# A change to a kernel

A Trainium2 kernel in raw Bass. Each change is traced through the code before it is run; then its result is given, and at the end why.

## The inputs

From the reference program:

~~~python
D_MODEL = 1024
BATCH = 1
SEQ = 128
DEPTH = 1
DEC_BATCH = 1
DEC_SEQ = 2048
PAST_LEN = 256
GRID_W = 64
MIX_WIDTH = D_MODEL
POOL_WINDOWS = (2, 4, 8, 16)
POOL_WIDTH = MIX_WIDTH // 4
POOL_GROUP = POOL_WIDTH // len(POOL_WINDOWS)
ATTN_WIDTH = MIX_WIDTH - POOL_WIDTH
N_HEADS = 6
HEAD_DIM = ATTN_WIDTH // (2 * N_HEADS)
V_DIM = 2 * HEAD_DIM
IN_WIDTH = POOL_WIDTH + 3 * ATTN_WIDTH
N_EXPERTS = 16
CAPACITY_FACTOR = 2
D_EXPERT = D_MODEL
ROPE_BASE = 10000.0
EPS = 1e-6
Q_BLOCK = 128
kernel_name = "hybrid_pool_diffattn_ec_moe_diffusion_step"
_drawn_inputs = setup_inputs
def setup_inputs(seed: int = 0) -> dict:
    key = jax.random.key(seed)
    ks = jax.random.split(key, 32)
    f32 = jnp.float32
    nrm = lambda k, shape, s: jax.random.normal(k, shape, f32) * s
    D = D_MODEL
    return {
        "x_prompt": nrm(ks[0], (BATCH, SEQ, D), 1.0),
        "x_sample": nrm(ks[1], (DEC_BATCH, DEC_SEQ, D), 1.0),
        "cache_k": nrm(ks[2], (DEC_BATCH, DEPTH, PAST_LEN, N_HEADS, 2, HEAD_DIM), 1.0),
        "cache_v": nrm(ks[3], (DEC_BATCH, DEPTH, PAST_LEN, N_HEADS, V_DIM), 1.0),
        "c": nrm(ks[4], (DEC_BATCH, D), 1.0),
        "c_ctx": nrm(ks[5], (D,), 1.0),
        "norm1_g": 1.0 + nrm(ks[6], (DEPTH, D), 0.02),
        "norm2_g": 1.0 + nrm(ks[7], (DEPTH, D), 0.02),
        "w_ada": nrm(ks[8], (DEPTH, D, 6 * D), 0.5 * D ** -0.5),
        "b_ada": nrm(ks[9], (DEPTH, 6 * D), 0.02),
        "w_in": nrm(ks[10], (DEPTH, D, IN_WIDTH), D ** -0.5),
        "q_norm_g": 1.0 + nrm(ks[11], (DEPTH, HEAD_DIM), 0.02),
        "k_norm_g": 1.0 + nrm(ks[12], (DEPTH, HEAD_DIM), 0.02),
        "lambda_q1": nrm(ks[13], (DEPTH, HEAD_DIM), 0.1),
        "lambda_k1": nrm(ks[14], (DEPTH, HEAD_DIM), 0.1),
        "lambda_q2": nrm(ks[15], (DEPTH, HEAD_DIM), 0.1),
        "lambda_k2": nrm(ks[16], (DEPTH, HEAD_DIM), 0.1),
        "subln_g": 1.0 + nrm(ks[17], (DEPTH, V_DIM), 0.02),
        "w_pool": nrm(ks[18], (DEPTH, len(POOL_WINDOWS), POOL_GROUP, POOL_GROUP), POOL_GROUP ** -0.5),
        "pool_scale": 1.0 + nrm(ks[19], (DEPTH, POOL_WIDTH), 0.1),
        "w_out": nrm(ks[20], (DEPTH, MIX_WIDTH, D), MIX_WIDTH ** -0.5),
        "w_router": nrm(ks[21], (DEPTH, D, N_EXPERTS), D ** -0.5),
        "w_gate": nrm(ks[22], (DEPTH, N_EXPERTS, D, D_EXPERT), D ** -0.5),
        "w_up": nrm(ks[23], (DEPTH, N_EXPERTS, D, D_EXPERT), D ** -0.5),
        "w_down": nrm(ks[24], (DEPTH, N_EXPERTS, D_EXPERT, D), D_EXPERT ** -0.5),
    }
def setup_inputs(seed=0):
    import zlib
    import numpy as np
    out = dict(_drawn_inputs(seed))
    spreads = {}
    factors = {'cache_k': 6.348,
     'cache_v': 5.296,
     'norm1_g': 2.875,
     'norm2_g': 8.0,
     'q_norm_g': 8.0,
     'k_norm_g': 3.16,
     'lambda_q1': 8.0,
     'lambda_k1': 8.0,
     'lambda_q2': 8.0,
     'lambda_k2': 8.0,
     'subln_g': 8.0,
     'pool_scale': 4.328}
    for name, (base, spread) in spreads.items():
        noise = np.random.default_rng([zlib.crc32(name.encode()), seed]).standard_normal(out[name].shape)
        drawn = base * np.exp(spread * noise) if base else spread * noise
        out[name] = __import__('jax').numpy.asarray(drawn.astype(out[name].dtype))
    for name, factor in factors.items():
        out[name] = (out[name] * factor).astype(out[name].dtype)
    return out
~~~

## The kernel

This version passes the check below. Parts that the changes do not touch are left out, as marked.

~~~python
from contextlib import ExitStack
import numpy as np
import concourse.bass as bass
from concourse import mybir
F32 = mybir.dt.float32
F32R = mybir.dt.float32r
BF16 = mybir.dt.bfloat16
U32 = mybir.dt.uint32
ALU = mybir.AluOpType
ACT = mybir.ActivationFunctionType
AX = mybir.AxisListType.X
P = 128
D = 1024
KD = D // P
T = 2048
TP = 128
NS = T // P
NT = NS + 1
# ... lines 19 to 28 left out
NE = 16
CAP = 2 * T // NE
CAPP = 2 * TP // NE
SLOTS = CAPP + CAP
PAD = 8
MODS = 6 * D
# ... lines 35 to 47 left out
        self.h, self.j, self.odd, self.first = h, j, odd, first
# ... lines 49 to 73 left out
class Event:
    def __init__(self, sem, per, par=None, sync=None):
        self.sem, self.par, self.sync = sem, par, sync
# ... lines 77 to 84 left out
    def before(self, s):
        if s.j is None:
            return self.start[(s.h, s.i)]
        base = self.start[(s.h, s.first + s.odd)]
        pair = self.per[(s.h, s.first)] + self.per[(s.h, s.first + 1)]
        return base + pair * s.j if pair else base
    def wait(self, eng, s, k=0):
# ... lines 92 to 101 left out
PIECE = KD * 3 * P // PIECES
# ... lines 103 to 107 left out
        for odd in range(2):
# ... lines 109 to 111 left out
def stage_heads(nc, g, io, outs, held):
# ... lines 113 to 115 left out
    TGROUPS = [[0, 1]] + [list(range(b, b + 4)) for b in range(2, BLOCKS, 4)]
# ... lines 117 to 119 left out
    with ExitStack() as ctx:
        def sb(name, shape, dt=F32):
            return ctx.enter_context(nc.sbuf_tensor(name, shape, dt))
        def lent(name, width):
            with nc.sbuf_tensor(name, [P, width], F32) as x:
                return x[:]
        def sem(name):
            sems.append(held.enter_context(nc.semaphore(name)))
            return sems[-1]
# ... lines 129 to 227 left out
        qT_dram = nc.dram_tensor("qT_d", (2, NS, P, 2 * P), F32).ap()
# ... lines 229 to 282 left out
        w_in, w_hi, w_lo = sem("w_in_h"), sem("w_hi"), sem("w_lo")
# ... lines 284 to 317 left out
        def _(sp):
# ... lines 319 to 321 left out
            def load_queries(t, prior):
                if t.front == "sample":
# ... lines 324 to 330 left out
                    turned = qT_dram[(t.h - 1) % 2, bass.ds(t.i, 1)].rearrange("o p c -> (o p) c")
                    sp.dma_start(qT[:, t.par, 0:2 * P].bitcast(F32), turned).then_inc(qT_in[t.par].sem, 16)
                    for a in range(2):
                        sp.dma_start(qT[HD * a:HD * a + HD, t.par, 2 * P:4 * P].bitcast(F32),
                                     turned[HD - HD * a:P - HD * a]).then_inc(qT_in[t.par].sem, 16)
# ... lines 336 to 349 left out
            def load_weights(h, parts=range(3)):
                if h:
                    sp.wait_ge(w_hi, PIECES * h)
# ... lines 353 to 469 left out
            def load_first_halves(s):
# ... lines 471 to 473 left out
                bias = io["b_ada"][0, 2 * D:MODS].rearrange("(i j c) -> j i c", j=4, c=64)
                for j in range(4):
                    for b in range(2):
                        dst = bias2[32 * j + b:32 * j + b + 1].rearrange("p (i c) -> p i c", c=64)
                        sp.dma_start(dst, bias[j:j + 1]).then_inc(mod2_in, 16)
# ... lines 479 to 543 left out
        def _(pe):
# ... lines 545 to 610 left out
            def weighted(s, n):
# ... lines 612 to 619 left out
                for m, b in enumerate(blocks):
                    vals = v[:, head % 2, b, :] if s.back == "sample" else vp[:, head % 2, :]
# ... lines 622 to 633 left out
            def project(s, ks):
                if ks[0] == 0:
# ... lines 636 to 640 left out
                    if s.zero:
                        pe.wait_ge(w_hi, PIECES * (s.h + 1))
# ... lines 643 to 862 left out
        def _(act):
            def copy_turned(s, n):
# ... lines 865 to 870 left out
                nc.scalar.copy(aT[:, n % 2, 0:w_], ps_t[:, n % 2, 0:w_]).then_inc(aT_act.sem, 1)
            def exps(s, c, some=slice(None)):
# ... lines 873 to 875 left out
                for n, (lo, hi) in list(enumerate(groups_of(s)))[some]:
# ... lines 877 to 882 left out
                    nc.scalar.activation(out, src, ACT.Exp, bias=negm[:, s.par, c:c + 1], scale=HD ** -0.5,
                                         accum_out=acc).then_inc(exp_done.sem, 1)
            def squares_kq(s):
                qk_copied.wait(act, s)
                ms_done.wait(act, s)
                for j in range(4):
                    nc.scalar.activation(qk2[:, j, :], qk[:, j, :], ACT.Square,
                                         accum_out=sq4[:, j:j + 1]).then_inc(sq_done.sem, 1)
                sq_done.wait(act, s, 4)
                r4_done.wait(act, s)
                nc.scalar.activation(ms4[:], sq4[:], ACT.Copy, bias=EPS, scale=1.0 / HD).then_inc(ms_done.sem, 1)
            def keep_half(s):
                ada2_done.wait(act, s, 1)
                nc.scalar.copy(mod2[:, bass.ds(64 * s.i, 64)], ps_m[:, 0:64]).then_inc(mod2_done.sem, 1)
            def square_out(s):
                o_done.wait(act, s, 1)
                oms_done.wait(act, s)
                nc.scalar.activation(o_sq[:], o[:], ACT.Square, accum_out=oss[:]).then_inc(o_sq_done.sem, 1)
            def split_kq(s):
                rot_done.wait(act, s, 1)
                kq_ready.wait(act, s)
                nc.scalar.copy(parts[:, :, 0, :].bitcast(F32R), rot[:]).then_inc(hi_done.sem, 1)
            def split_past(s):
# ... lines 906 to 908 left out
                nc.scalar.copy(past_parts[:, :, :, 0, :].bitcast(F32R), past[:]).then_inc(past_hi, 1)
# ... lines 910 to 915 left out
            def copy_projected(s):
# ... lines 917 to 919 left out
                nc.scalar.copy(qk[:].rearrange("p j d -> p (j d)"), projected(s)[:, 0:2 * P]).then_inc(qk_copied.sem, 1)
# ... lines 921 to 927 left out
                nc.scalar.copy(dst, projected(s)[:, 2 * P:3 * P]).then_inc(v_copied.sem, 1)
            def split_piece(s):
                act.wait_ge(w_in, 48 * (s.h + 2))
                qkv_ready.wait(act, Slot(s.h, 1))
                nc.scalar.copy(flat(w[:, (s.h + 1) % 2, 0])[:, bass.ds(PIECE * piece_of(s), PIECE)],
                               w_raw[:].rearrange("p k c n -> p (k c n)")[:, bass.ds(PIECE * piece_of(s), PIECE)]
                               ).then_inc(w_hi, 1)
            def square_rows(t):
# ... lines 936 to 938 left out
                nc.scalar.activation(junk[t >= 3], xt[:, t % 4, :], ACT.Square, accum_out=ss[:, t:t + 1]).then_inc(ss_done, 1)
            def copy_spread(j):
                act.wait_ge(rows_ready, 2 - j)
                for half in range(2):
                    src = (ps_s[:, half * 512:half * 512 + 512], ps_t[:, half, :])[j]
                    nc.scalar.copy(rows_s[:, j, half * 512:half * 512 + 512], src).then_inc(rows_copied, 1)
            def copy_prompt(n):
                j, half = 1 - n // 2, n % 2
                act.wait_ge(rows_p_ready, n + 1)
                nc.scalar.copy(rows_p[:, j, half * 512:half * 512 + 512], ps_m[:]).then_inc(rows_p_copied, 1)
# ... lines 949 to 957 left out
            def copy_pool(t):
# ... lines 959 to 961 left out
                nc.scalar.copy(p_tok[:, t % 2, :], ps_s[:, 2048:2048 + POOL]).then_inc(p_copied, 1)
            def high_pooled(n):
# ... lines 964 to 967 left out
                nc.scalar.activation(cat_of(n)[:, :, 0, :].bitcast(F32R), mixed_at(n).rearrange("p (t c) -> p t c", c=P),
                                     ACT.Copy, scale=pscale[:, n % 2:n % 2 + 1]).then_inc(catp_hi, 1)
            def copy_kq(s):
                kq_ready.wait(act, s, 1)
                qT_saved[s.par].wait(act, s)
                nc.scalar.copy(qT_out[:, s.par, :], ps_t[:, 1, 0:2 * P]).then_inc(kq_copied.sem, 1)
                nc.scalar.copy(kT[:, 0, :, PAST + P * (s.i - 1):PAST + P * s.i],
                               ps_t[:, 1, 2 * P:4 * P].rearrange("p (c n) -> p c n", c=2)).then_inc(kq_copied.sem, 1)
            def copy_pT(s):
# ... lines 977 to 980 left out
                nc.scalar.copy(dst, ps_t[:, 0, 2 * P:4 * P].rearrange("p (f n) -> p f n", f=2)).then_inc(pT_copied, 1)
# ... lines 982 to 985 left out
            def split_rest(h):
                act.wait_ge(w_in, 48 * (h + 1))
                for n in range(PIECES):
                    sl = slice(PIECE * n, PIECE * n + PIECE)
                    nc.scalar.copy(flat(w[:, h % 2, 0])[:, sl], w_raw[:].rearrange("p k c n -> p (k c n)")[:, sl]).then_inc(w_hi, 1)
# ... lines 991 to 1030 left out
            def body(s):
# ... lines 1032 to 1058 left out
                if s.h == H - 1 and s.j is None and s.i == NS - 1:
                    act.wait_ge(blk_zero, 5)
                    nc.scalar.copy(scT_wide[:, :, 0:2], scT[:]).then_inc(c_silu, 1)
# ... lines 1062 to 1076 left out
            nc.scalar.copy(wp[:, 0], wp_raw).then_inc(wp_hi, 1)
# ... lines 1078 to 1091 left out
        def _(pool):
# ... lines 1093 to 1096 left out
            def rotate(s):
# ... lines 1098 to 1105 left out
                nc.gpsimd.tensor_tensor(cosp[:], qkn[:], t[:, 0], ALU.mult).then_inc(cos_done.sem, 1)
                def halves(x, b):
                    return x.rearrange("p j (a b c) -> p (j a) b c", a=2, b=2)[:, :, b, :]
                for b in range(2):
                    nc.gpsimd.tensor_tensor(halves(sinp[:], b), halves(qkn[:], 1 - b), halves(t[:, 1], b),
                                            ALU.mult).then_inc(sin_done.sem, 1)
# ... lines 1112 to 1117 left out
                nc.gpsimd.tensor_tensor(rot[:], cosp[:], sinp[:], ALU.add).then_inc(rot_done.sem, 1)
# ... lines 1119 to 1153 left out
            nc.gpsimd.affine_select(out=g.ident[:], in_=g.ident[:], compare_op=ALU.not_equal, fill=1.0, base=0,
                                    pattern=[[-1, P]], channel_multiplier=1).then_inc(g.consts, 1)
# ... lines 1156 to 1162 left out
            nc.gpsimd.memset(pT[:, :, PAD + T:LP], 0.0).then_inc(pads_zero, 1)
# ... lines 1164 to 1170 left out
        def _(dve):
            def coefficient(s):
# ... lines 1173 to 1175 left out
                nc.vector.tensor_reduce(l[:], sums, AX, ALU.add).then_inc(l_sum.sem, 1)
# ... lines 1177 to 1180 left out
                nc.vector.scalar_tensor_tensor(coef[:], l[:, 0:1], rl[:, 1:2], neglam[:], ALU.mult,
                                               ALU.mult).then_inc(coef_done.sem, 1)
                coef_done.wait(dve, s, 1)
            def mix(s, n):
                if s.back == "sample":
                    lo, hi = TGROUPS[n][0] * P, (TGROUPS[n][-1] + 1) * P
# ... lines 1187 to 1189 left out
                nc.vector.scalar_tensor_tensor(a, b, coef[:], a, ALU.mult, ALU.add).then_inc(mixed.sem, 1)
            def maximum(s, c, n):
                lo, hi = groups_of(s)[n]
# ... lines 1193 to 1195 left out
                nc.vector.tensor_reduce(mx[:, c, n:n + 1], ps_s[:, at:at + hi - lo], AX, ALU.max).then_inc(mx_part.sem, 1)
            def negate(s, c):
# ... lines 1198 to 1202 left out
                nc.vector.tensor_scalar(negm[:, s.par, c:c + 1], mxc[:, c:c + 1], -HD ** -0.5, None,
                                        ALU.mult).then_inc(negm_done.sem, 1)
            def normal_kq(s):
# ... lines 1206 to 1208 left out
                nc.vector.tensor_tensor(qkn[:], qk[:], r4[:].rearrange("p (j o) -> p j o", o=1).broadcast_to([P, 4, HD]),
                                        ALU.mult).then_inc(qkn_done.sem, 1)
# ... lines 1211 to 1230 left out
            def split_piece(s):
                dve.wait_ge(w_hi, PIECES * (s.h + 1) + piece_of(s) + 1)
                sl = bass.ds(PIECE * piece_of(s), PIECE)
                nc.vector.tensor_tensor(flat(w[:, (s.h + 1) % 2, 1])[:, sl],
                                        w_raw[:].rearrange("p k c n -> p (k c n)")[:, sl],
                                        flat(w[:, (s.h + 1) % 2, 0])[:, sl].bitcast(F32), ALU.subtract).then_inc(w_lo, 1)
            def evacuate(s):
# ... lines 1238 to 1240 left out
                nc.vector.tensor_scalar(o[:], ps_m[:, 0:P], rl[:, 0:1], None, ALU.mult).then_inc(o_done.sem, 1)
            def mean_square(s):
                o_sq_done.wait(dve, s, 1)
                orr_done.wait(dve, s)
                nc.vector.tensor_scalar(oms[:], oss[:], 1.0 / P, EPS, ALU.mult, ALU.add).then_inc(oms_done.sem, 1)
            def normal_out(s):
                orr_done.wait(dve, s, 1)
                oT_ready.wait(dve, s)
                nc.vector.tensor_scalar(on[:], o[:], orr[:], None, ALU.mult).then_inc(on_done.sem, 1)
            def split_out(s):
                oT_ready.wait(dve, s, 1)
                cat_saved[s.par].wait(dve, s, 0)
                turned = out_at(s)
                nc.vector.tensor_scalar(cat[:, s.par, 0, :], turned, sg[:], None, ALU.mult).then_inc(o_hi.sem, 1)
# ... lines 1255 to 1258 left out
            def mod_rows(n):
# ... lines 1260 to 1264 left out
                nc.vector.tensor_tensor(mod[:, 512 * n:512 * n + 512], ps_s[:, 512 * n:512 * n + 512],
                                        mod[:, 512 * n:512 * n + 512], ALU.add).then_inc(mod_done, 1)
            def means(t):
                dve.wait_ge(ss_done, t + 1)
                nc.vector.tensor_scalar(ms[:, t:t + 1], ss[:, t:t + 1], 1.0 / D, EPS, ALU.mult, ALU.add).then_inc(msx_done, 1)
            def scale_rows(t):
# ... lines 1271 to 1276 left out
                nc.vector.scalar_tensor_tensor(xt[:, t % 4, :], xt[:, t % 4, :], rinv[:, t:t + 1], rows[:, 0, :], ALU.mult,
                                               ALU.mult).then_inc(xs_done, 1)
                dve.wait_ge(xs_done, 2 * t + 1)
                nc.vector.tensor_tensor(xt[:, t % 4, :], xt[:, t % 4, :], rows[:, 1, :], ALU.add).then_inc(xs_done, 1)
# ... lines 1281 to 1286 left out
            def make_tab(s):
# ... lines 1288 to 1295 left out
                for n in range(2):
                    ins = nc.vector.tensor_tensor(
# ... lines 1298 to 1302 left out
            def linked(ins):
                made[0] += 1
                ins.then_inc(chain, 1)
            def settled():
                dve.wait_ge(chain, made[0])
            def pool_sums(n):
# ... lines 1309 to 1329 left out
                for side, at, wanted in ((0, PAD, t0 in (0, NS)), (1, size, t0 in (NS - 2, NS))):
                    for r, x in ((0, one), (64, two)):
                        if wanted:
                            linked(nc.vector.tensor_tensor(x[r:r + 64, at:at + PAD], x[r:r + 64, at:at + PAD],
                                                           edge[r:r + 64, fc, side, :], ALU.mult))
                settled()
                if 2 <= n < LATE:
                    dve.wait_ge(mix_ready, n - 1)
                for r, x in ((0, one), (64, two)):
                    nc.vector.scalar_tensor_tensor(pooled_of(n)[r:r + 64, :], x[r:r + 64, PAD:PAD + size],
                                                   inv_w[r:r + 64, fc:fc + 1], src[r:r + 64, PAD:PAD + size],
                                                   ALU.mult, ALU.subtract).then_inc(pooled_done, 1)
                dve.wait_ge(pooled_done, 2 * (n + 1))
            def low_pooled(n):
                dve.wait_ge(catp_hi, n + 1)
                nc.vector.scalar_tensor_tensor(cat_of(n)[:, :, 1, :].bitcast(F32R),
                                               mixed_at(n).rearrange("p (t c) -> p t c", c=P),
                                               pscale[:, n % 2:n % 2 + 1], cat_of(n)[:, :, 0, :], ALU.mult,
                                               ALU.subtract).then_inc(catp_lo, 1)
            def split_rest(h):
                for n in range(PIECES):
                    sl = slice(PIECE * n, PIECE * n + PIECE)
                    dve.wait_ge(w_hi, PIECES * h + n + 1)
                    nc.vector.tensor_tensor(flat(w[:, h % 2, 1])[:, sl], w_raw[:].rearrange("p k c n -> p (k c n)")[:, sl],
                                            flat(w[:, h % 2, 0])[:, sl].bitcast(F32), ALU.subtract).then_inc(w_lo, 1)
# ... lines 1355 to 1375 left out
            def add_bias(s):
                dve.wait_ge(mod2_in, 16 * 8)
                mod2_done.wait(dve, s)
                nc.vector.tensor_tensor(mod2, mod2, bias2, ALU.add).then_inc(mod2_done.sem, 1)
# ... lines 1380 to 1476 left out
            nc.vector.tensor_reduce(quarter, g.ident[:].rearrange("p (j c) -> p c j", j=4), AX, ALU.add).then_inc(picked, 1)
            dve.wait_ge(picked, 1)
            for b in range(2):
                nc.vector.tensor_copy(picker[:, b, :], quarter[:, b:b + 1].broadcast_to([P, P])).then_inc(picked, 1)
            dve.wait_ge(b_in, 16)
            nc.vector.tensor_scalar(mod[0:2, D:2 * D], mod[0:2, D:2 * D], 1.0, None, ALU.add).then_inc(picked, 1)
            for n in range(4):
                mod_rows(n)
                if n >= 2:
                    half = slice(512 * n - D, 512 * n - D + 512)
                    dve.wait_ge(g1_in, 16)
                    dve.wait_ge(mod_done, n + 1)
                    nc.vector.tensor_tensor(g1row[:, half], mod[:, 512 * n:512 * n + 512], g1row[:, half],
                                            ALU.mult).then_inc(a_row, 1)
# ... lines 1491 to 1501 left out
            nc.vector.tensor_tensor(lam_prod, pairs[:, :, 0, :], pairs[:, :, 1, :], ALU.mult).then_inc(lam_step, 1)
            dve.wait_ge(lam_step, 1)
            nc.vector.tensor_reduce(lam2[:], lam_prod, AX, ALU.add).then_inc(lam_step, 1)
# ... lines 1505 to 1507 left out
            nc.vector.tensor_scalar(neglam[:], neglam[:], -LAMBDA_INIT, None, ALU.add).then_inc(lam_step, 1)
            nc.vector.tensor_scalar(sg[:], sg_raw[:], 1.0 - LAMBDA_INIT, None, ALU.mult).then_inc(lam_step, 1)
# ... lines 1510 to 1519 left out
def stage_output(nc, g, io, outs, held):
    LOOP_FROM, LOOP_PAIRS = 3, 6
    sems = []
    with ExitStack() as ctx:
        def sb(name, shape, dt=F32):
            return ctx.enter_context(nc.sbuf_tensor(name, shape, dt))
        def sem(name):
            sems.append(held.enter_context(nc.semaphore(name)))
            return sems[-1]
# ... lines 1529 to 1561 left out
        def run_tiles(eng, body):
            for t in range(LOOP_FROM):
                body(t, t % 2, 0, t // 2)
            with eng.Fori(0, LOOP_PAIRS) as j:
                for odd in range(2):
                    t = LOOP_FROM + 2 * j + odd
                    body(t, (LOOP_FROM + odd) % 2, 0, j + (LOOP_FROM + odd) // 2)
# ... lines 1569 to 1668 left out
        def _(dve):
# ... lines 1670 to 1673 left out
            def make_rows(b):
                dve.wait_ge(gate_in if b else rows_in, 16 * 4)
                nc.vector.scalar_tensor_tensor(rows[:, b, 2, :], rows[:, b, 2, :], 1.0, g2[:], ALU.add,
                                               ALU.mult).then_inc(rows_made, 1)
                dve.wait_ge(rows_made, b + 1)
            def softmax(t):
# ... lines 1680 to 1683 left out
                nc.vector.tensor_scalar(nmax[:], lmax[:], -1.0, None, ALU.mult).then_inc(nmax_done, 1)
# ... lines 1685 to 1688 left out
                nc.vector.tensor_scalar(dst, lexp[:], lrec[:], None, ALU.mult).then_inc(aff_done, 1)
            def body(t, par, prompt, before):
# ... lines 1691 to 1696 left out
                for half in range(2):
                    sl = slice(512 * half, 512 * half + 512)
                    nc.vector.tensor_tensor(x1[:, par, sl], ps_y[:, par, half, :], rows[:, prompt, 0, sl],
                                            ALU.mult).then_inc(gated, 1)
                wait_positive(dve, x_in[par], 16 * before + 16)
                wait_positive(dve, gated, 2 * t + 2)
                nc.vector.tensor_tensor(x1[:, par, :], x1[:, par, :], xt[:, par, :], ALU.add).then_inc(x1_done, 1)
# ... lines 1704 to 1708 left out
                nc.vector.tensor_scalar(ms[:, par:par + 1], ss[:, par:par + 1], 1.0 / D, EPS, ALU.mult,
                                        ALU.add).then_inc(ms_done, 1)
# ... lines 1711 to 1713 left out
                nc.vector.scalar_tensor_tensor(h2[:, par, :], x1[:, par, :], rinv[:, par:par + 1],
                                               rows[:, prompt, 2, :], ALU.mult, ALU.mult).then_inc(scaled, 1)
                wait_positive(dve, scaled, t + 1)
                nc.vector.tensor_tensor(h2[:, par, :], h2[:, par, :], rows[:, prompt, 1, :], ALU.add).then_inc(h2_done, 1)
# ... lines 1718 to 1720 left out
        def _(act):
            for k in range(KD):
                act.wait_ge(wraw_in[k], 16)
                nc.scalar.copy(w[:, 0, k, :], w_raw[:, k, :]).then_inc(whi, 1)
            def exponentials(t):
                wait_positive(act, nmax_done, t + 1)
                wait_positive(act, aff_done, t)
                nc.scalar.activation(lexp[:], ps_l[:, 0:NE], ACT.Exp, bias=nmax[:], accum_out=lsum[:]).then_inc(lexp_done, 1)
            def copies(t):
                wait_positive(act, logits_ready, t)
                for half in range(2):
                    wait_positive(act, h2T_ready, 2 * t + half + 1)
                    nc.scalar.copy(h2T[:, 4 * half:4 * half + 4, :],
                                   ps_t[:, half, :].rearrange("p (k c) -> p k c", c=P)).then_inc(h2T_done, 1)
            def body(t, par, prompt, before):
# ... lines 1736 to 1741 left out
                nc.scalar.activation(junk[:], x1[:, par, :], ACT.Square, accum_out=ss[:, par:par + 1]).then_inc(ss_done, 1)
# ... lines 1743 to 1748 left out
                wait_positive(pool, ms_done, t + 1)
                wait_positive(pool, scaled, t - 1)
                nc.gpsimd.tensor_tensor(rinv[:, par:par + 1], ms[:, par:par + 1], g.nhalf[:, 0:1],
                                        ALU.pow).then_inc(rinv_done, 1)
            clear_spent(pool, spent)
            run_tiles(pool, body)
RAW, RING, EARLY = 4, 3, 3
def open_weights(nc, g, ctx):
    g.raw = ctx.enter_context(nc.sbuf_tensor("e_raw", [P, RAW, 2048], F32))
    g.ew = ctx.enter_context(nc.sbuf_tensor("e_w", [P, RING, 2, 2048], F32R))
    g.h2p = ctx.enter_context(nc.sbuf_tensor("h2_prompt", [P, D], F32))
    g.gate2 = ctx.enter_context(nc.sbuf_tensor("gate2", [P, 2, D], F32))
    g.raw_in = [ctx.enter_context(nc.semaphore(f"raw_in{q}")) for q in range(RAW)]
    g.w_hi, g.w_lo, g.h2p_in, g.gate2_in = (
        ctx.enter_context(nc.semaphore(n)) for n in ("e_whi", "e_wlo", "h2p_in", "gate2_in"))
def slab_source(io, e, s):
    name, q = ("w_down", s - 8) if s >= 8 else ("w_gate" if s % 2 == 0 else "w_up", s // 2)
# ... lines 1766 to 1772 stand in the diff
            return ctx.enter_context(nc.sbuf_tensor(name, shape, dt))
        def sem(name):
            sems.append(held.enter_context(nc.semaphore(name)))
            return sems[-1]
        ones = sb("ones", [P, 2, P], BF16)
# ... lines 1778 to 1784 stand in the diff
        same = sb("same", [P, P], BF16)
        lane = sb("lane", [P, P], U32)
        lane2 = sb("lane2", [P, P], U32)
        offset = sb("offset", [P, 2], U32)
        cand = sb("cand", [P, 2], U32)
        bound = sb("bound", [P, 2], U32)
        digit = sb("digit", [P, 2], U32)
        mask = sb("mask", [P, NT, NE], BF16)
        above = sb("above", [P, NT, NE])
        equal = sb("equal", [P, NT, NE], BF16)
        room = sb("room", [P, 2, NE])
        pick = sb("pick", [P, NT, NE])
        sel = sb("sel", [P, NT, NE], BF16)
        rest = sb("rest", [P, NT, NE])
        ps_c = ctx.enter_context(nc.psum_tensor("ps_c", [P, 512], F32))
        ps_r = ctx.enter_context(nc.psum_tensor("ps_r", [P, NS, NE], F32))
        pad_r = ctx.enter_context(nc.psum_tensor("pad_r", [P, 256], F32))
        ps_rp = ctx.enter_context(nc.psum_tensor("ps_rp", [P, 512], F32))
        ps_w = ctx.enter_context(nc.psum_tensor("ps_w", [P, 4, 512], F32))
# ... lines 1804 to 1809 stand in the diff
        block = ctx.enter_context(nc.Block())
        @block.sync
        def _(sp):
            for s in range(RAW):
                sp.dma_start(g.raw[:, s, :].rearrange("p (k n) -> p k n", n=256), slab_source(io, 0, s)
                             ).then_inc(g.raw_in[s], 16)
            sp.dma_start(g.h2p[:], g.h2[NS * P:NT * P, :]).then_inc(g.h2p_in, 16)
            sp.dma_start(g.gate2[:, 0, :], g.mod[0, 5 * D:6 * D].partition_broadcast(P)).then_inc(g.gate2_in, 16)
            sp.dma_start(g.gate2[:, 1, :], g.mod[1, 5 * D:6 * D].partition_broadcast(P)).then_inc(g.gate2_in, 16)
        def over_tiles(x, n):
            return x.rearrange("p (o e) -> p o e", o=1).broadcast_to([P, n, NE])
        @block.vector
        def _(dve):
            made = [0]
            def linked(ins):
                made[0] += 1
                ins.then_inc(step, 1)
            def settled():
                dve.wait_ge(step, made[0])
            linked(nc.vector.memset(caps[:, 0:1], float(CAP)))
            linked(nc.vector.memset(caps[:, 1:2], float(CAPP)))
            linked(nc.vector.memset(cand[:], 0))
            for n in range(2):
                rows = slice(8 * n, 8 * n + 8 + n)
                src = g.aff[:, rows, :].rearrange("p t (o e) -> p t o e", o=1)
                nc.vector.tensor_copy(wide[:, rows], src.broadcast_to([P, 8 + n, STEPS, NE])).then_inc(spread, 1)
            dve.wait_ge(made_lanes, 2)
            linked(nc.vector.tensor_scalar(lane2[:], lane[:], NE - 1, None, ALU.bitwise_and))
            linked(nc.vector.tensor_scalar(offset[:, 1:2], offset[:, 0:1], 4, 3 * (ROUNDS - 1), ALU.logical_shift_right,
# ... lines 1839 to 1870 stand in the diff
            settled()
            linked(nc.vector.tensor_copy(wide[:, 0, :, :].rearrange("p k e -> p (k e)").bitcast(U32), cand[:, 0:1].broadcast_to([P, P])))
            linked(nc.vector.tensor_copy(wide[:, 1, :, :].rearrange("p k e -> p (k e)").bitcast(U32), cand[:, 1:2].broadcast_to([P, P])))
            wide_done = made[0]
            dve.wait_ge(th_ready, 1)
            for n, rows in enumerate((slice(0, NS), slice(NS, NT))):
                th = over_tiles(ps_c[:, P * n + P:P * n + P + NE], rows.stop - rows.start)
                linked(nc.vector.tensor_tensor(mask[:, rows, :], g.aff[:, rows, :], th, ALU.is_gt))
                linked(nc.vector.tensor_tensor(equal[:, rows, :], g.aff[:, rows, :], th, ALU.is_equal))
            settled()
            masks_done = made[0]
            linked(nc.vector.tensor_copy(above[:], mask[:]))
            dve.wait_ge(counted, 1)
            linked(nc.vector.tensor_scalar(room[:].rearrange("p b e -> p (b e)"), ps_c[:, 0:2 * NE], -1.0, float(CAP),
                                           ALU.mult, ALU.add))
            settled()
            dve.wait_ge(ranks, 1)
            linked(nc.vector.tensor_tensor(pick[:, 0:NS, :], ps_r[:], over_tiles(room[:, 0, :], NS), ALU.is_lt))
            linked(nc.vector.tensor_tensor(pick[:, NS, :], ps_rp[:, 0:NE], room[:, 1, :], ALU.is_lt))
            settled()
            linked(nc.vector.tensor_tensor(pick[:], pick[:], equal[:], ALU.mult))
            settled()
            linked(nc.vector.tensor_tensor(sel[:], pick[:], above[:], ALU.add))
            sel_done = made[0]
            settled()
            linked(nc.vector.tensor_copy(g.vals[:, :, :, 2], g.aff[:]))
            settled()
            linked(nc.vector.tensor_tensor(rest[:], g.aff[:], g.vals[:, :, :, 2], ALU.subtract))
            settled()
            linked(nc.vector.tensor_copy(g.vals[:, :, :, 3], rest[:]))
            settled()
            linked(nc.vector.tensor_tensor(g.vals[:, :, :, 4], rest[:], g.vals[:, :, :, 3], ALU.subtract))
            dve.wait_ge(ranks, 2)
            linked(nc.vector.scalar_tensor_tensor(g.place[:, 0:NS, :], ps_r[:], 1.0, sel[:, 0:NS, :], ALU.add, ALU.mult))
            linked(nc.vector.scalar_tensor_tensor(g.place[:, NS, :], ps_rp[:, 0:NE], 1.0, sel[:, NS, :], ALU.add,
                                                  ALU.mult))
            settled()
            g.sel_steps = (wide_done, masks_done, sel_done)
        @block.gpsimd
        def _(pool):
            nc.gpsimd.iota(lane[:], [[1, P]], base=P, channel_multiplier=-1).then_inc(made_lanes, 1)
            nc.gpsimd.iota(offset[:, 0:1], [[0, 1]], base=0, channel_multiplier=1).then_inc(made_lanes, 1)
            for n, value in enumerate((1.0, float(RATIO))):
                nc.gpsimd.memset(ones[:, n, :], value).then_inc(set_up, 1)
            pool.wait_ge(set_up, 2)
# ... lines 1916 to 1930 stand in the diff
                for n in range(4):
                    if n % 2 == 0:
                        pool.wait_ge(step, g.round_steps[2 * s + n // 2])
                    sl = slice(512 * n, 512 * n + 512)
                    nc.gpsimd.tensor_tensor(g.ew[:, s, 1, sl], g.raw[:, s, sl], g.ew[:, s, 0, sl].bitcast(F32),
# ... lines 1936 to 1950 stand in the diff
            def count():
                for t in range(NS):
                    nc.tensor.matmul(ps_c[:, 0:NE], ones[:, 0, :], mask[:, t, :], start=(t == 0), stop=(t == NS - 1))
                return nc.tensor.matmul(ps_c[:, NE:2 * NE], ones[:, 1, :], mask[:, NS, :], start=True, stop=True)
            def turn(n):
                pe.wait_ge(spread, n // 2 + 1 if n < 4 else 2)
                for t in range(4 * n, min(4 * n + 4, NT)):
                    at = (t % 4) * P
                    mm = nc.tensor.transpose(ps_w[:, n, at:at + P] if n < 4 else ps_rp[:, 0:P],
                                             wide[:, t].rearrange("p k e -> p (k e)"), g.ident[:])
                mm.then_inc(turned, 1)
            def rank(m, unit):
                nc.tensor.matmul(ps_r[:], tri[:, 0, :], m[:, 0:NS, :], start=True, stop=False, skip_group_check=True)
                for t in range(NS - 1):
                    later = m[:, t:t + 1, :].broadcast_to([P, NS - 1 - t, NE])
                    nc.tensor.matmul(ps_r[:, t + 1:NS, :], ones[:, 0, :], later, start=False, stop=(t == NS - 2),
                                     skip_group_check=True)
# ... lines 1968 to 1971 left out
            for r in range(ROUNDS):
# ... lines 1973 to 1984 left out
def stage_experts(nc, g, io, outs):
# ... lines 1986 to 1988 left out
    with ExitStack() as ctx:
        def sb(name, shape, dt=F32):
            return ctx.enter_context(nc.sbuf_tensor(name, shape, dt))
        def sem(name):
            sems.append(ctx.enter_context(nc.semaphore(name)))
            return sems[-1]
        raw, w, h2p, gate2 = g.raw, g.ew, g.h2p, g.gate2
        hot = sb("hot", [P, NS, CAP], BF16)
# ... lines 1997 to 2003 left out
        i_next = sb("i_next", [P, 3], U32)
        i_cur = sb("i_cur", [P, 3], U32)
# ... lines 2006 to 2017 left out
        raw_in, w_hi, w_lo, h2p_in, gate2_in = g.raw_in, g.w_hi, g.w_lo, g.h2p_in, g.gate2_in
        sems.extend(raw_in + [w_hi, w_lo, h2p_in, gate2_in])
# ... lines 2020 to 2046 left out
        def _(sp):
            def body(e, before, more):
                for s in range(0 if before else RAW, SLABS):
# ... lines 2050 to 2055 left out
                    sp.dma_start(raw[:, s % RAW, :].rearrange("p (k n) -> p k n", n=256), slab_source(io, e, s)
                                 ).then_inc(raw_in[s % RAW], 16)
            run_experts(sp, body)
        @block.gpsimd
        def _(pool):
# ... lines 2061 to 2071 left out
            def scatter(e, more):
# ... lines 2073 to 2078 left out
                for n in range(3):
# ... lines 2080 to 2083 left out
                    nc.gpsimd.indirect_dma_start(dst, bass.IndirectOffsetOnAxis(i_cur[0:rows, n:n + 1], 0),
                                                 y[0:rows, n, :], None, compute_op=ALU.add).then_inc(added, 16)
# ... lines 2086 to 2095 left out
        def _(pe):
# ... lines 2097 to 2125 left out
            def turn_back(e, d):
# ... lines 2127 to 2129 left out
                for f in range(2):
                    at = ((2 * d + f) % 4) * P
                    for m, (c0, wd) in enumerate(TILES):
# ... lines 2133 to 2203 left out
        def _(act):
            def split(e, s, more):
                if isinstance(e, int) and e == 0 and s < EARLY:
# ... lines 2207 to 2211 left out
                wait_positive(act, raw_in[s % RAW], 16 * (3 * e + s // RAW + 1))
                wait_read(act, e, s - RING)
                nc.scalar.copy(w[:, s % RING, 0, :], raw[:, s % RAW, :]).then_inc(w_hi, 1)
            def picked(p):
                act.wait_ge(xTp_ready, p + 1)
                nc.scalar.copy(xTp[:, :, 0, 2 * p:2 * p + 2, :].rearrange("p e k c -> p k e c"), picked_at(p)
                               ).then_inc(xTp_hi, 1)
            def place_prompt(e):
# ... lines 2220 to 2223 left out
                nc.scalar.copy(xT[:, :, :, 0:CAPP], src).then_inc(xT_placed, 1)
            def turned(e, p):
                wait_positive(act, xT_ready, PAIRS * e + p + 1)
                nc.scalar.copy(xT[:, 0, 2 * p:2 * p + 2, CAPP:], turned_at(e, p)).then_inc(xT_hi, 1)
            def body(e, before, more):
                for s in range(SLABS):
                    split(e, s + 2, more)
                    if s < 8:
# ... lines 2232 to 2236 left out
                        else:
                            wait_positive(act, h32_done, 4 * e + q + 1)
                            nc.scalar.copy(hid[:, 0, 2 * q:2 * q + 2, :], h32[:]).then_inc(hid_hi, 1)
                    else:
                        d = s - 8
                        wait_positive(act, yT_turned, 4 * e + d - 1)
                        for f in range(2):
                            wait_positive(act, yT_ready, 8 * e + 2 * d + f + 1)
                            nc.scalar.copy(yT[:, d % 2, f, :], ps_gu[:, 2 * (d % 2) + f, 0:SLOTS]).then_inc(yT_copied, 1)
                            if more and f == 0:
                                turned(e + 1, d)
# ... lines 2248 to 2252 left out
            for p in range(PAIRS):
                turned(0, p)
            run_experts(act, body)
        @block.vector
        def _(dve):
            def one_hot(e):
                wait_positive(dve, listed, e)
                at = g.place[:, :, bass.ds(e, 1)]
                nc.vector.tensor_tensor(hot[:], g.slots[:].rearrange("p (o c) -> p o c", o=1).broadcast_to([P, NS, CAP]),
                                        at[:, 0:NS].broadcast_to([P, NS, CAP]), ALU.is_equal).then_inc(hot_done, 1)
                nc.vector.tensor_tensor(hot_p[:], g.slots[:, 0:CAPP],
                                        at[:, NS].broadcast_to([P, CAPP]), ALU.is_equal).then_inc(hot_done, 1)
                nc.vector.tensor_copy(vcur[:], g.vals[:, :, bass.ds(e, 1), :].rearrange("p t o c -> p t (o c)")
                                      ).then_inc(hot_done, 1)
            def first_hot():
                for t in range(NS):
                    ins = nc.vector.tensor_scalar(hot[:, t, :], g.slots[:], place_0[:, t:t + 1], None, ALU.is_equal)
                ins.then_inc(hot_done, 1)
                nc.vector.tensor_tensor(hot_p[:], g.slots[:, 0:CAPP], g.place[:, NS, 0:1].broadcast_to([P, CAPP]),
                                        ALU.is_equal).then_inc(hot_done, 1)
            def read_list(e):
# ... lines 2274 to 2280 left out
                nc.vector.scalar_tensor_tensor(i_next[:], found[:, :, 1], float(P), found[:, :, 0], ALU.mult,
                                               ALU.add).then_inc(idx_done, 1)
                nc.vector.tensor_tensor(gsum[:], found[:, :, 3], found[:, :, 4], ALU.add).then_inc(gs1, 1)
                wait_positive(dve, gs1, e + 1)
                nc.vector.tensor_tensor(g_next[:], found[:, :, 2], gsum[:], ALU.add).then_inc(gs2, 1)
            def move_list(e):
# ... lines 2287 to 2289 left out
                nc.vector.tensor_tensor(i_cur[:], i_next[:], g.tile_off[:], ALU.subtract).then_inc(moved, 1)
                nc.vector.tensor_copy(g_cur[:], g_next[:]).then_inc(moved, 1)
            def split(e, s, more):
                if isinstance(e, int) and e == 0 and s < EARLY:
# ... lines 2294 to 2298 left out
                wait_positive(dve, w_hi, SLABS * e + s + 1)
                nc.vector.tensor_tensor(w[:, s % RING, 1, :], raw[:, s % RAW, :], w[:, s % RING, 0, :].bitcast(F32),
                                        ALU.subtract).then_inc(w_lo, 1)
            def picked(p):
                dve.wait_ge(xTp_hi, p + 1)
                hi, lo = (xTp[:, :, a, 2 * p:2 * p + 2, :].rearrange("p e k c -> p k e c") for a in range(2))
                nc.vector.tensor_tensor(lo, picked_at(p), hi.bitcast(F32), ALU.subtract).then_inc(xTp_lo, 1)
            def turned(e, p):
                wait_positive(dve, xT_hi, PAIRS * e + p + 1)
                hi, lo = (xT[:, a, 2 * p:2 * p + 2, CAPP:] for a in range(2))
                nc.vector.tensor_tensor(lo, turned_at(e, p), hi.bitcast(F32), ALU.subtract).then_inc(xT_lo, 1)
# ... lines 2310 to 2313 left out
            def result(e, half):
                wait_positive(dve, yT_turned, 4 * e + 2 * half + 2)
                wait_positive(dve, moved, 2 * e + 2)
                for m in range(3):
                    rows = CAPP if m == 0 else P
                    sl = slice(512 * half, 512 * half + 512)
                    nc.vector.scalar_tensor_tensor(y[0:rows, m, sl], ps_d[0:rows, m, :], g_cur[0:rows, m:m + 1],
                                                   gate2[0:rows, int(m == 0), sl], ALU.mult, ALU.mult).then_inc(y_done, 1)
            def body(e, before, more):
                for s in range(SLABS):
# ... lines 2324 to 2332 left out
                    if s < 8 and s % 2 == 1:
# ... lines 2334 to 2337 left out
                        nc.vector.tensor_tensor(h32[:], sg_[:], ps_gu[:, 2:4, 0:SLOTS], ALU.mult).then_inc(h32_done, 1)
# ... lines 2339 to 2341 left out
                    if s >= 8 and more:
                        turned(e + 1, s - 8)
                if not more:
                    result(e, 1)
            nc.vector.memset(found[:], float(NS)).then_inc(found_set, 1)
            nc.vector.tensor_copy(place_0[:], g.place[:, 0:NS, 0]).then_inc(found_set, 1)
            nc.vector.tensor_copy(vcur[:], g.vals[:, :, 0, :]).then_inc(hot_done, 1)
            dve.wait_ge(found_set, 2)
            first_hot()
            nc.vector.tensor_tensor(hot_all[:], g.slots[:, 0:CAPP].rearrange("p (o c) -> p o c", o=1).broadcast_to(
                [P, NE, CAPP]), g.place[:, NS, :].rearrange("p (e o) -> p e o", o=1).broadcast_to([P, NE, CAPP]),
# ... lines 2353 to 2356 left out
            for p in range(PAIRS):
                turned(0, p)
            dve.wait_ge(gate2_in, 32)
            run_experts(dve, body)
def build(nc, io, outs, stop=None):
# ... lines 2362 to 2367 left out
    with ExitStack() as ctx:
        def sb(name, shape, dt=F32):
            return ctx.enter_context(nc.sbuf_tensor(name, shape, dt))
# ... lines 2371 to 2380 left out
        g.slots = sb("slots", [P, CAP], BF16)
        g.vals = sb("vals", [P, NT, NE, 5], BF16)
        g.tile_off = sb("tile_off", [P, 3])
# ... lines 2384 to 2418 left out
def kernel(**inputs):
# ... lines 2420 to 2425 left out
    io = {name: nc.dram_tensor(name, a.shape, F32, kind="ExternalInput").ap() for name, a in arrays.items()}
# ... lines 2427 to 2430 left out
~~~

## The check

Each version is built for the chip and then run in the instruction-level simulator with its race detector on. The run must end, and the outputs must be finite and agree with the reference within bounds. A version can fail by a data race, a semaphore race, a deadlock, NaN or inf, wrong values, a read of memory that it has not written, or a refusal by the build. The simulator fills memory that was never written with NaN and refuses most reads of bytes that still belong to an earlier tile. The race detector takes semaphore waits and drains, with what follows from them, as order. Queue order serves between TensorE's matmuls and transposes, except in the row-tile case below; on another engine it does not order a compute instruction's write after an earlier compute instruction's read, whatever the distance. It also counts as data races, when nothing orders them, two engines on one PSUM bank and 32-partition quadrant, reads included; two matmuls from different row tiles of one tiling mode into one bank and quadrant; and two Pool instructions in which different Q7 cores both read or both write the same 16 partitions, the cores being counted from each operand's start partition. A wait on an engine's compute instruction covers its earlier compute instructions. Most reads of SBUF or PSUM bytes last written under another tensor's name are refused, padding included.

## Change 1, to the kernel above

~~~diff
--- before.py
+++ after.py
@@ -1766,7 +1766,7 @@
     src = io[name][0].rearrange("e (k p) n -> e p k n", p=P)
     return src[bass.ds(e, 1), :, :, 256 * q:256 * q + 256].rearrange("o p k n -> (o p) k n")
 def stage_select(nc, g, io, held):
-    ROUNDS, STEPS = 10, 8
+    ROUNDS, STEPS, SIGNED, LIFT = 10, 8, 1024, 2.0 ** 100
     sems = []
     with ExitStack() as ctx:
         def sb(name, shape, dt=F32):
@@ -1778,7 +1778,11 @@
         tri = sb("tri", [P, 2, P], BF16)
         wide = sb("wide", [P, NT, STEPS, NE])
         affT = sb("affT", [P, NT * P])
+        odd = sb("odd", [P, SIGNED])
         passing = sb("passing", [P, T], BF16)
+        signs = sb("signs", [P, SIGNED], BF16)
+        sign_sum = sb("sign_sum", [P, 1])
+        lifted = sb("lifted", [P, 1])
         count_s = sb("count_s", [P, 2])
         caps = sb("caps", [P, 2])
         ind = sb("ind", [P, 2], BF16)
@@ -1804,6 +1808,8 @@
         set_up, tri_made = sem("set_up"), sem("tri_made")
         spread, turned, turned_s, turned_p, made_lanes = (sem(n) for n in ("spread", "sel_turned", "sel_act", "sel_dve", "made_lanes"))
         tried, judged, found_digit, th_ready, counted = (sem(n) for n in ("tried", "judged", "found_digit", "th_ready", "counted"))
+        odd_made, bound_made, lift_done, tallied, halved = (
+            sem(n) for n in ("odd_made", "bound_made", "lift_done", "tallied", "halved"))
         step, ranks, iotas, low_part = sem("sel_step"), sem("ranks"), sem("iotas"), sem("low_part")
         RATIO = CAP // CAPP
         spent, g.spent = g.spent, sems
@@ -1839,32 +1845,48 @@
                                            ALU.logical_shift_left))
             settled()
             linked(nc.vector.tensor_scalar(same[:], lane2[:], 0.0, None, ALU.is_equal))
-            linked(nc.vector.tensor_copy(bound[:], offset[:, 1:2].broadcast_to([P, 2])))
+            nc.vector.tensor_copy(bound[:], offset[:, 1:2].broadcast_to([P, 2])).then_inc(bound_made, 1)
+            dve.wait_ge(bound_made, 1)
             settled()
             linked(nc.vector.memset(same[0:NE, :], 0.0))
-            for n in (1, 3):
+            for n in range(2):
                 dve.wait_ge(turned, n + 1)
-                nc.vector.tensor_copy(affT[:, 512 * n:512 * n + 512], ps_w[:, n, :]).then_inc(turned_p, 1)
-            dve.wait_ge(turned_p, 2)
-            dve.wait_ge(turned_s, 3)
+                nc.vector.tensor_scalar(odd[:, 512 * n:512 * n + 512].bitcast(U32), ps_w[:, n, :].bitcast(U32), 1, None,
+                                        ALU.bitwise_or).then_inc(odd_made, 1)
+            dve.wait_ge(turned, 4)
+            nc.vector.tensor_copy(affT[:, 512 * 3:512 * 4], ps_w[:, 3, :]).then_inc(turned_p, 1)
+            dve.wait_ge(turned_p, 1)
+            dve.wait_ge(turned_s, 4)
             round_steps = []
             for r in range(ROUNDS):
                 shift = 3 * (ROUNDS - 1 - r)
+                shared = r + 1 < ROUNDS
                 settled()
-                for n, (lo, hi) in enumerate(((0, T), (T, NT * P))):
+                for n, (lo, hi) in enumerate(((SIGNED if shared else 0, T), (T, NT * P))):
                     linked(nc.vector.tensor_scalar(passing[:, 0:hi - lo], affT[:, lo:hi], bound[:, n:n + 1].bitcast(F32), None,
                                                    ALU.is_ge, ALU.add, accum_out=count_s[:, n:n + 1]))
                     settled()
+                if shared:
+                    dve.wait_ge(tallied, r + 1)
+                    linked(nc.vector.tensor_scalar(caps[:, 0:1], sign_sum[:], 0.5, float(CAP - SIGNED // 2), ALU.mult, ALU.add))
+                    settled()
                 nc.vector.tensor_tensor(ind[:], count_s[:], caps[:], ALU.is_ge).then_inc(tried, 1)
-                if r + 1 < ROUNDS:
+                if shared:
                     linked(nc.vector.tensor_scalar(offset[:, 1:2], offset[:, 1:2], 3, None, ALU.logical_shift_right))
+                if r:
+                    linked(nc.vector.tensor_tensor(cand[:], digit[:], cand[:], ALU.bitwise_or))
                 dve.wait_ge(judged, r + 1)
+                if r + 2 == ROUNDS:
+                    linked(nc.vector.memset(caps[:, 0:1], float(CAP)))
+                settled()
                 linked(nc.vector.tensor_scalar(digit[:], ps_c[:, 0:2], float(1 << shift), None, ALU.mult))
                 settled()
-                if r + 1 < ROUNDS:
-                    linked(nc.vector.scalar_tensor_tensor(bound[:], digit[:], offset[:, 1:2], cand[:], ALU.bitwise_or,
-                                                          ALU.bitwise_or))
-                linked(nc.vector.tensor_tensor(cand[:], digit[:], cand[:], ALU.bitwise_or))
+                if shared:
+                    nc.vector.scalar_tensor_tensor(bound[:], digit[:], offset[:, 1:2], cand[:], ALU.bitwise_or,
+                                                   ALU.bitwise_or).then_inc(bound_made, 1)
+                    dve.wait_ge(bound_made, r + 2)
+                else:
+                    linked(nc.vector.tensor_tensor(cand[:], digit[:], cand[:], ALU.bitwise_or))
                 if r >= 1:
                     round_steps.append(made[0])
             g.round_steps = round_steps
@@ -1916,15 +1938,6 @@
             for n in range(2):
                 nc.gpsimd.affine_select(out=tri[:, n, :], in_=ones[:, n, :], compare_op=ALU.is_gt, fill=0.0, base=0,
                                         pattern=[[1, P]], channel_multiplier=-1).then_inc(tri_made, 1)
-            nc.gpsimd.iota(g.slots[:], [[1, CAP]], base=1, channel_multiplier=0,
-                           allow_small_or_imprecise_dtypes=True).then_inc(iotas, 1)
-            nc.gpsimd.iota(g.vals[:, :, :, 0], [[0, NT], [0, NE]], base=0, channel_multiplier=1,
-                           allow_small_or_imprecise_dtypes=True).then_inc(iotas, 1)
-            nc.gpsimd.iota(g.vals[:, :, :, 1], [[1, NT], [0, NE]], base=0, channel_multiplier=0,
-                           allow_small_or_imprecise_dtypes=True).then_inc(iotas, 1)
-            nc.gpsimd.memset(g.tile_off[:], 0.0).then_inc(iotas, 1)
-            pool.wait_ge(iotas, 4)
-            nc.gpsimd.memset(g.tile_off[:, 0:1], float(T)).then_inc(iotas, 1)
             clear_spent(pool, spent)
             for s in range(EARLY):
                 pool.wait_ge(g.w_hi, s + 1)
@@ -1936,15 +1949,36 @@
                                             ALU.subtract).then_inc(low_part, 1)
                 pool.wait_ge(low_part, 4 * s + 4)
                 pool.sem_inc(g.w_lo, 1)
+            nc.gpsimd.iota(g.slots[:], [[1, CAP]], base=1, channel_multiplier=0,
+                           allow_small_or_imprecise_dtypes=True).then_inc(iotas, 1)
+            nc.gpsimd.iota(g.vals[:, :, :, 0], [[0, NT], [0, NE]], base=0, channel_multiplier=1,
+                           allow_small_or_imprecise_dtypes=True).then_inc(iotas, 1)
+            nc.gpsimd.iota(g.vals[:, :, :, 1], [[1, NT], [0, NE]], base=0, channel_multiplier=0,
+                           allow_small_or_imprecise_dtypes=True).then_inc(iotas, 1)
+            nc.gpsimd.memset(g.tile_off[:], 0.0).then_inc(iotas, 1)
+            pool.wait_ge(iotas, 4)
+            nc.gpsimd.memset(g.tile_off[:, 0:1], float(T)).then_inc(iotas, 1)
         @block.scalar
         def _(act):
-            for n in (0, 2, 4):
+            for n in (0, 1, 2, 4):
                 act.wait_ge(turned, n + 1)
                 src = ps_w[:, n, :] if n < 4 else ps_rp[:, 0:P]
                 nc.scalar.copy(affT[:, 512 * n:min(512 * n + 512, NT * P)], src).then_inc(turned_s, 1)
-            for s in range(EARLY):
-                act.wait_ge(g.raw_in[s], 16)
-                nc.scalar.copy(g.ew[:, s, 0, :], g.raw[:, s, :]).then_inc(g.w_hi, 1)
+            for r in range(ROUNDS - 1):
+                act.wait_ge(bound_made, r + 1)
+                nc.scalar.activation(lifted[:], bound[:, 0:1].bitcast(F32), ACT.Copy, scale=LIFT).then_inc(lift_done, 1)
+                if r == 0:
+                    act.wait_ge(odd_made, 2)
+                act.wait_ge(lift_done, r + 1)
+                nc.scalar.activation(signs[:], odd[:], ACT.Sign, bias=lifted[:], scale=-LIFT,
+                                     accum_out=sign_sum[:]).then_inc(tallied, 1)
+                s, second = divmod(r, 2)
+                if s < EARLY:
+                    act.wait_ge(g.raw_in[s], 16)
+                    if second:
+                        act.wait_ge(halved, s + 1)
+                    sl = slice(1024 * second, 1024 * second + 1024)
+                    nc.scalar.copy(g.ew[:, s, 0, sl], g.raw[:, s, sl]).then_inc(g.w_hi if second else halved, 1)
         @block.tensor
         def _(pe):
             wide_done, masks_done, sel_done = g.sel_steps
~~~

### Trace

1. Hunks in order.
- Constants: adds `SIGNED = 1024`, `LIFT = 2.0 ** 100`.
- New SBUF tensors `odd` [128,1024] fp32, `signs` [128,1024] bf16, `sign_sum`, `lifted` [128,1].
- New semaphores `odd_made`, `bound_made`, `lift_done`, `tallied`, `halved`.
- VectorE: `bound` signals `bound_made`. The copies of `ps_w[:, 1]` and `ps_w[:, 3]` become OR-ings of `ps_w[:, 0]`, `ps_w[:, 1]` into `odd`, plus a copy of `ps_w[:, 3]`. The `turned_s` wait goes from 3 to 4. The round loop counts `affT[:, 1024:2048]` in rounds 0 to 8, rewrites `caps[:, 0:1]`, and moves the `cand` update.
- Pool: the iota block moves behind the `EARLY` loop.
- ScalarE: copies n = 0, 1, 2, 4. Nine rounds of `lifted` and `Sign` follow, with the `g.ew` copies split into halves.

2. PSUM banks. `ps_c` is 512 fp32, one 2 KiB bank. `ps_r` and `pad_r` are 256 fp32 each, half a bank's worth, and `ps_rp` is 512 fp32, one bank. `ps_w` is [128, 4, 512] fp32, so each `ps_w[:, n, :]` is a whole bank on all 128 partitions, that is on all four quadrants. `turn(n)` writes `ps_w[:, n, at:at + P]` and ends with `mm.then_inc(turned, 1)`, so `turned` reaches n + 1 after turn n.

3. Readers of `ps_w` before the change: ScalarE read n = 0, 2 and `ps_rp`, VectorE read n = 1, 3. No bank had two readers.

Readers after the change:
- `ps_w[:, 0]`: ScalarE `act.wait_ge(turned, 1)`, then `nc.scalar.copy(affT[:, 0:512], ps_w[:, 0, :])`. VectorE `dve.wait_ge(turned, 1)`, then `tensor_scalar(odd[:, 0:512]..., ps_w[:, 0, :].bitcast(U32), 1, None, ALU.bitwise_or)`.
- `ps_w[:, 1]`: both engines again, each behind `turned >= 2`.
- `ps_w[:, 2]`: ScalarE only. `ps_w[:, 3]`: VectorE only.

4. Does anything order the two reads of `ps_w[:, 0]`? The VectorE waits ahead of its read are `made_lanes`, `settled()` on `step`, `bound_made >= 1` and `turned >= 1`. Those are raised by Pool, by VectorE itself and by TensorE. ScalarE raises `turned_s`, but `dve.wait_ge(turned_s, 4)` stands after both OR instructions.

In the other direction, the only ScalarE wait ahead of its first copy is `turned >= 1`. `act.wait_ge(odd_made, 2)` stands in round 0, after all four copies.

An indirect path through TensorE would need turn 0 to wait on one of the two reads. `turn` waits only on `spread`, which VectorE raises before the OR. TensorE cannot wait on `turned_s` before raising the `turned` that the copy needs.

So two engines read the same bank and quadrants with no order between them. The check counts this as a data race, reads included. The Trainium skill, PSUM — Partial Sum Buffer, states that a ScalarE read against a VectorE read in one bank and quadrant raises a collision error on trn2 and can return wrong data.

5. `ps_w[:, 1]`. Both reads wait on `turned >= 2` and on nothing from each other. `odd_made` reaches 2 only for the round-0 wait, and `turned_s` is waited on only after the copy of bank 3. This is a second instance of the same conflict.

6. Does the build refuse earlier? The OR reads one PSUM tensor as U32 and writes U32 into SBUF. The PSUM page allows VectorE reads of any dtype at element alignment, with one PSUM tensor input. `ACT.Copy` with an immediate scale, and an activation with pointer bias and `accum_out`, are operand forms that the Trainium skill, ScalarE: Activation LUTs, describes. That page lists sign among its functions.

SBUF grows by 4096 + 2048 + 8 bytes per partition. The total cannot be formed because the `build` allocations are left out. Five more semaphores are added, and the full count is not printed. No printed line forces a refusal.

7. First writes. `odd` is fully written by the two ORs, and ScalarE reads it behind `odd_made >= 2`. `affT` columns 0:1536 and 2048:2176 come from ScalarE (four increments, `turned_s >= 4`), and 1536:2048 from VectorE (`turned_p >= 1`). All 2176 columns are covered before round 0. `lifted` is written before `lift_done >= r + 1`, and `sign_sum` is read behind `tallied >= r + 1`.

8. Round handshake. `bound_made` is 1 after setup and r + 2 after round r for r = 0..8, ending at 10. ScalarE waits for 1..9.
- Does VectorE overwrite `bound` while ScalarE reads it? In round r the chain is `lifted` → `lift_done` → `Sign` → `tallied`, then `dve.wait_ge(tallied, r + 1)`, then the `bound` write. That wait closes it.
- Does `Sign` of round r + 1 overwrite `sign_sum` under the `caps` read? `settled()` follows that read, then the `bound` write raises `bound_made`, which ScalarE waits on. Ordered.
- `lifted` rewrite after the `Sign` read: ordered through `tallied` → VectorE → `bound_made`.
- `memset(caps[:, 0:1])` at r = 8 follows `judged >= 9`. The TensorE round body is left out, so its wait on `tried` is not confirmed.

9. Arithmetic. `Sign` computes sign(LIFT·bound − LIFT·odd), so the sum is below − above, with below + above = 1024. Hence above = 512 − sum/2. The test count + above ≥ 256 becomes count ≥ 256 − 512 + sum/2, which matches `0.5` and `float(CAP - SIGNED // 2)`. In rounds 0 to 8 the bound is a multiple of 8, so an odd pattern never ties with it. `cand` takes digit r − 1 in round r before the `bound` write, and round 9 takes digit 8 and then digit 9. The values agree.

10. Weight halves. r = 0..5 gives s = 0, 0, 1, 1, 2, 2. `halved` and `g.w_hi` each reach 3, as Pool's `wait_ge(g.w_hi, s + 1)` needs. `round_steps` still holds 9 entries, and indices 0..5 are used. Neither VectorE nor ScalarE waits on Pool's loop in the printed lines, so no cycle appears.

11. Moved iotas. The first printed write of `g.vals` by VectorE goes to elements 2 to 4, and the iotas write elements 0 and 1, which are different bytes. `pool.wait_ge(iotas, 4)` moves with the block. Reads of `g.slots` and `g.tile_off` lie in `stage_experts`, whose ordering lines are left out.

12. Weighing. The unordered ScalarE and VectorE reads of `ps_w[:, 0]` come before round 0 and lack an ordering wait on every schedule. `ps_w[:, 1]` repeats the fault. A refusal for space or semaphores would come earlier but is only possible, not shown. The forecast is a data race, as a PSUM bank conflict on `ps_w[:, 0]`.

Verdict before the run: it fails with a data race (chance of passing: 4 in 100).

### Result

The version failed with a data race.

~~~text
PsumBankConflict: PSUM bank conflict (core 0): DVE READ(ps_w) and the earlier Activation READ(ps_w) both use PSUM bank 4, partitions 0-31, and nothing orders them: the earlier instruction is Activation instruction #2156 and engine DVE is only synchronized with Activation instructions through #2155.
Prior Instruction I-18225 : ACT TensorCopy wait:S[sel_turned]>=1 out=[dt.float32@affT_set:[[2176, 128], [1, 512]]] in=[dt.float32@ps_w_set:[[2048, 128], [1, 512]]]  update:S[sel_act]++1
Current Instruction I-17938 : DVE TensorScalarPtr wait:S[sel_turned]>=1 out=[dt.uint32@odd_set:[[1024, 128], [1, 512]]] in=[dt.uint32@ps_w_set:[[2048, 128], [1, 512]], 1] op0=AluOpType.bitwise_or reverse0=False op1=AluOpType.bypass reverse1=False apply_transpose=False is_tensor_scalar_addr=False is_scalar_tensor_tensor=False is_tensor_tensor_scan=False negate_second_output=False  update:S[odd_made]++1
~~~

## Trying a fix

Steps 4 and 5 found this fault: bank 4 is `ps_w[:, 0]`, and both readers, I-18225 and I-17938, wait only for `sel_turned` >= 1. The repair must order the two banks' OR reads after ScalarE's copies; `turned_s` already counts those in order.

~~~diff
--- before.py
+++ after.py
@@ -1851,5 +1851,5 @@
             linked(nc.vector.memset(same[0:NE, :], 0.0))
             for n in range(2):
-                dve.wait_ge(turned, n + 1)
+                dve.wait_ge(turned_s, n + 1)
                 nc.vector.tensor_scalar(odd[:, 512 * n:512 * n + 512].bitcast(U32), ps_w[:, n, :].bitcast(U32), 1, None,
                                         ALU.bitwise_or).then_inc(odd_made, 1)
~~~

ScalarE copies n = 0 and n = 1 first, so `turned_s` >= n + 1 follows its read of that bank, and through its own wait the transposes too. Those copies wait on nothing from VectorE, so no cycle arises, and no space or semaphore is added. The remaining risk is a fault that the first one hid, in the left-out TensorE rounds or in the readers of the moved iotas; the printed handshakes look closed, so passing is likely. Chance of passing: 85 in 100.

The patched version passed the check.

The pass confirms that the two `turned_s` waits cure both bank conflicts and that no later fault shows in the check, though the patched version was not run on a chip. It gives up the overlap of the two engines' reads there, which the rule forbids. The forecast's "Those copies wait on nothing from VectorE" holds for their own waits only: `turned` rests on `spread`, which VectorE raises, but ahead of the ORs, so there is no cycle. Its "must" asks more than the rule: the opposite order, with ScalarE's copies behind `odd_made`, would meet it too.

## Why change 1 failed

The deciding rule comes from the check: two engines on one PSUM bank and quadrant need an order, reads included. Before the change ScalarE read n = 0, 2 and VectorE n = 1, 3, so each of those banks had one reader. A chip would be harmed whenever the two reads overlap in time (not run).

The trace in hindsight. Step 4 decided it, by listing the waits ahead of both reads and finding none between the two engines. Step 3's "No bank had two readers" holds for the four banks of `ps_w` only: `ps_rp`, which it lists under ScalarE, is read later by VectorE as well, behind `ranks`. The reported bank 4 for `ps_w[:, 0]` fits `ps_c`, `ps_r`, `pad_r` and `ps_rp` taking banks 0 to 3, one each, though `ps_r` and `pad_r` are only 256 fp32 each. Step 5's second conflict went unreported, and the patched version does not have it. The run settles step 6's doubts over SBUF space and semaphore count, since the build accepted the kernel. Steps 6, 8 and 11 rested on left-out lines: the allocations, the TensorE round body and the ordering into `stage_experts`. The patched version keeps the TensorE round body and the moved iotas, which settles steps 8 and 11 for the simulator only.

To carry over. When a change redistributes PSUM accesses between engines, list the engines that read or write each bank. Where two engines access one bank and quadrant, reads included, check that waits order one access after the other, directly or through another engine. A shared wait on the TensorE producer does not order two readers.
